# Expert loop: half-width hand-over of the expert output (evacuation, low part, scatter order) and a new place for one weight split per item

A Trainium2 kernel in raw Bass, reviewed for correctness before it was run.

## The reference

~~~python
import math
import jax, jax.numpy as jnp
from jax import lax
import numpy as np
D_MODEL = 1024
BATCH = 1
SEQ = 256
DEPTH = 2
BRANCH_WIDTH = 512
N_BRANCHES = 3
HEAD_DIM = 64
NSA_HEADS = BRANCH_WIDTH // HEAD_DIM
NSA_KV_GROUPS = 2
NSA_GROUP = NSA_HEADS // NSA_KV_GROUPS
NSA_WIDTH = NSA_HEADS * HEAD_DIM
CMP_LEN = 32
CMP_STRIDE = 16
SLC_BLOCK = 64
SLC_TOPN = 16
WINDOW = 512
CMP_HIDDEN = 256
Q_BLOCK = 128
CONV_WIDTH = BRANCH_WIDTH
CONV_K = 3
RET_HEADS = 4
RET_HEAD_DIM = BRANCH_WIDTH // RET_HEADS
RET_WIDTH = RET_HEADS * RET_HEAD_DIM
RET_CHUNK = 128
ROPE_BASE = 10000.0
D_FF = 3584
N_EXPERTS = 8
TOP_K = 2
N_DENSE = (DEPTH + 1) // 2
N_MOE = DEPTH // 2
LN_EPS = 1e-5
ALPHA = (2.0 * DEPTH) ** 0.25
BETA = (8.0 * DEPTH) ** -0.25
SPLIT_SIZES = (NSA_WIDTH, 6 * NSA_KV_GROUPS * HEAD_DIM, 3 * NSA_HEADS,
               CONV_WIDTH, CONV_WIDTH, CONV_WIDTH,
               RET_WIDTH, RET_WIDTH, RET_WIDTH, RET_WIDTH,
               N_BRANCHES * D_MODEL)
IN_COLS = sum(SPLIT_SIZES)
kernel_name = "hybrid_nsa_conv_retention_moe_deepnorm"
def split_points():
    pts, acc = [], 0
    for s in SPLIT_SIZES[:-1]:
        acc += s
        pts.append(acc)
    return pts
def layer_norm(x, g, b):
    xf = x.astype(jnp.float32)
    mu = xf.mean(-1, keepdims=True)
    var = jnp.square(xf - mu).mean(-1, keepdims=True)
    return ((xf - mu) * lax.rsqrt(var + LN_EPS)).astype(x.dtype) * g + b
def masked_softmax(s, mask):
    s = jnp.where(mask, s.astype(jnp.float32), -jnp.inf)
    m = jnp.max(s, axis=-1, keepdims=True)
    m = jnp.where(jnp.isfinite(m), m, 0.0)
    p = jnp.exp(s - m)
    return p / jnp.maximum(p.sum(-1, keepdims=True), 1e-30)
def nsa_compress(kv, pos, w1, b1, w2, b2):
    b, t, g, dh = kv.shape
    chunks = kv.reshape(b, t // CMP_STRIDE, CMP_STRIDE, g, dh)
    blocks = jnp.concatenate([chunks[:, :-1], chunks[:, 1:]], axis=2) + pos[:, None, :]
    nc = blocks.shape[1]
    flat = blocks.transpose(0, 1, 3, 2, 4).reshape(b, nc, g, CMP_LEN * dh)
    hid = jax.nn.gelu(flat @ w1 + b1)
    return hid @ w2 + b2
def nsa_attention(q, k_cmp, v_cmp, k_slc, v_slc, k_win, v_win, gates):
    b, t, h, dh = q.shape
    G, R = NSA_KV_GROUPS, NSA_GROUP
    qg = q.reshape(b, t, G, R, dh).transpose(0, 2, 3, 1, 4) * (dh ** -0.5)
    kc = k_cmp.transpose(0, 2, 1, 3)
    vc = v_cmp.transpose(0, 2, 1, 3)
    nc = kc.shape[2]
    n_sel = t // SLC_BLOCK
    topn = min(SLC_TOPN, n_sel)
    ratio = SLC_BLOCK // CMP_STRIDE
    ks = k_slc.transpose(0, 2, 1, 3).reshape(b, G, n_sel, SLC_BLOCK, dh)
    vs = v_slc.transpose(0, 2, 1, 3).reshape(b, G, n_sel, SLC_BLOCK, dh)
    pad_w = ((0, 0), (0, 0), (WINDOW, 0), (0, 0))
    kw = jnp.pad(k_win.transpose(0, 2, 1, 3), pad_w)
    vw = jnp.pad(v_win.transpose(0, 2, 1, 3), pad_w)
    cmp_end = jnp.arange(nc) * CMP_STRIDE + CMP_LEN - 1
    right_pad = ratio * (n_sel + 1) - 1 - nc
    b_idx = jnp.arange(b)[:, None, None, None]
    g_idx = jnp.arange(G)[None, :, None, None]
    j_blk = jnp.arange(n_sel)
    def block_fn(qb):
        q0 = qb * Q_BLOCK
        tq = q0 + jnp.arange(Q_BLOCK)
        qq = lax.dynamic_slice_in_dim(qg, q0, Q_BLOCK, axis=3)
        s_c = jnp.einsum('bgrqd,bgnd->bgrqn', qq, kc)
        p_c = masked_softmax(s_c, cmp_end[None, :] <= tq[:, None])
        o_c = jnp.einsum('bgrqn,bgnd->bgrqd', p_c.astype(vc.dtype), vc)
        p_grp = p_c.sum(axis=2)
        p_pad = jnp.pad(p_grp, ((0, 0), (0, 0), (0, 0), (1, right_pad)))
        P = p_pad.reshape(b, G, Q_BLOCK, n_sel + 1, ratio)
        score = (P[..., :n_sel, 0] + 2.0 * (P[..., :n_sel, 1] + P[..., :n_sel, 2] + P[..., :n_sel, 3])
                 + P[..., 1:, 0])
        cur = tq // SLC_BLOCK
        valid = j_blk[None, :] <= cur[:, None]
        forced = (j_blk[None, :] == 0) | (j_blk[None, :] == cur[:, None]) | (j_blk[None, :] == cur[:, None] - 1)
        score = jnp.where(forced, 1e9, score)
        score = jnp.where(valid, score, -1.0)
        _, idx = lax.top_k(score, topn)
        k_sel = ks[b_idx, g_idx, idx]
        v_sel = vs[b_idx, g_idx, idx]
        s_s = jnp.einsum('bgrqd,bgqnkd->bgrqnk', qq, k_sel).reshape(b, G, R, Q_BLOCK, -1)
        kpos_s = idx[..., None] * SLC_BLOCK + jnp.arange(SLC_BLOCK)
        m_s = (kpos_s <= tq[None, None, :, None, None]).reshape(b, G, 1, Q_BLOCK, -1)
        p_s = masked_softmax(s_s, m_s).reshape(b, G, R, Q_BLOCK, topn, SLC_BLOCK)
        o_s = jnp.einsum('bgrqnk,bgqnkd->bgrqd', p_s.astype(v_sel.dtype), v_sel)
        kwb = lax.dynamic_slice_in_dim(kw, q0, Q_BLOCK + WINDOW, axis=2)
        vwb = lax.dynamic_slice_in_dim(vw, q0, Q_BLOCK + WINDOW, axis=2)
        kpos_w = q0 - WINDOW + jnp.arange(Q_BLOCK + WINDOW)
        m_w = ((kpos_w[None, :] <= tq[:, None]) & (kpos_w[None, :] > tq[:, None] - WINDOW)
               & (kpos_w[None, :] >= 0))
        s_w = jnp.einsum('bgrqd,bgkd->bgrqk', qq, kwb)
        p_w = masked_softmax(s_w, m_w)
        o_w = jnp.einsum('bgrqk,bgkd->bgrqd', p_w.astype(vwb.dtype), vwb)
        return o_c, o_s, o_w
    o_c, o_s, o_w = lax.map(block_fn, jnp.arange(t // Q_BLOCK))
    def to_bthd(o):
        return o.transpose(1, 0, 4, 2, 3, 5).reshape(b, t, h, dh)
    y = gates[..., 0:1] * to_bthd(o_c) + gates[..., 1:2] * to_bthd(o_s) + gates[..., 2:3] * to_bthd(o_w)
    return y.reshape(b, t, h * dh)
def short_conv(bx, cx, hx, w_conv):
    u = cx * hx
    y = lax.conv_general_dilated(u, w_conv[:, None, :], window_strides=(1,), padding=((CONV_K - 1, 0),),
                                 dimension_numbers=('NWC', 'WIO', 'NWC'), feature_group_count=CONV_WIDTH)
    return bx * y
def rotary(x, pos):
    d = x.shape[-1]
    inv = ROPE_BASE ** (-jnp.arange(0, d, 2, dtype=jnp.float32) / d)
    ang = pos.astype(jnp.float32)[:, None] * inv[None, :]
    cos = jnp.cos(ang)[None, :, None, :].astype(x.dtype)
    sin = jnp.sin(ang)[None, :, None, :].astype(x.dtype)
    x1, x2 = x[..., : d // 2], x[..., d // 2:]
    return jnp.concatenate([x1 * cos - x2 * sin, x1 * sin + x2 * cos], axis=-1)
def retention(q, k, v):
    b, t, h, d = q.shape
    C = RET_CHUNK
    n = t // C
    log_g = jnp.log(1.0 - 2.0 ** (-5.0 - jnp.arange(h, dtype=jnp.float32)))
    idx = jnp.arange(C, dtype=jnp.float32)
    diff = idx[:, None] - idx[None, :]
    decay_in = jnp.where(diff >= 0, jnp.exp(log_g[:, None, None] * jnp.maximum(diff, 0.0)), 0.0)
    q_dec = jnp.exp(log_g[:, None] * (idx + 1.0))[None, :, :, None]
    k_dec = jnp.exp(log_g[:, None] * (C - 1.0 - idx))[None, :, :, None]
    chunk_dec = jnp.exp(log_g * C)[None, :, None, None]
    def chunks(a):
        return a.astype(jnp.float32).reshape(b, n, C, h, d).transpose(1, 0, 3, 2, 4)
    def step(state, inp):
        qi, ki, vi = inp
        inner = jnp.einsum('bhqd,bhkd->bhqk', qi, ki) * decay_in
        o = jnp.einsum('bhqk,bhkd->bhqd', inner, vi) + jnp.einsum('bhqd,bhde->bhqe', qi, state) * q_dec
        state = state * chunk_dec + jnp.einsum('bhkd,bhke->bhde', ki * k_dec, vi)
        return state, o
    state0 = jnp.zeros((b, h, d, d), jnp.float32)
    _, o = lax.scan(step, state0, (chunks(q), chunks(k), chunks(v)))
    return o.transpose(1, 0, 3, 2, 4).reshape(b, t, h, d).astype(q.dtype)
def group_norm(o, g, bias):
    of = o.astype(jnp.float32)
    mu = of.mean(-1, keepdims=True)
    var = jnp.square(of - mu).mean(-1, keepdims=True)
    y = ((of - mu) * lax.rsqrt(var + LN_EPS)).astype(o.dtype)
    return y.reshape(o.shape[0], o.shape[1], -1) * g + bias
def token_mixer(x, w_in, cmp_pos, cmp_w1, cmp_b1, cmp_w2, cmp_b2, conv_w, gn_g, gn_b, w_br, w_out):
    b, t, _ = x.shape
    hcat = x @ w_in
    (q, kv, ngate, cb, cc, ch, rq, rk, rv, rg, mgate) = jnp.split(hcat, split_points(), axis=-1)
    q = q.reshape(b, t, NSA_HEADS, HEAD_DIM)
    kv = kv.reshape(b, t, 3, 2, NSA_KV_GROUPS, HEAD_DIM)
    k_cmp = nsa_compress(kv[:, :, 0, 0], cmp_pos[0], cmp_w1[0], cmp_b1[0], cmp_w2[0], cmp_b2[0])
    v_cmp = nsa_compress(kv[:, :, 0, 1], cmp_pos[1], cmp_w1[1], cmp_b1[1], cmp_w2[1], cmp_b2[1])
    nsa_g = jax.nn.sigmoid(ngate).reshape(b, t, NSA_HEADS, 3)
    y_a = nsa_attention(q, k_cmp, v_cmp, kv[:, :, 1, 0], kv[:, :, 1, 1], kv[:, :, 2, 0], kv[:, :, 2, 1], nsa_g)
    y_b = short_conv(cb, cc, ch, conv_w)
    pos = jnp.arange(t)
    rq = rotary(rq.reshape(b, t, RET_HEADS, RET_HEAD_DIM), pos)
    rk = rotary(rk.reshape(b, t, RET_HEADS, RET_HEAD_DIM), pos) * (RET_HEAD_DIM ** -0.5)
    o_r = retention(rq, rk, rv.reshape(b, t, RET_HEADS, RET_HEAD_DIM))
    y_c = jax.nn.silu(rg) * group_norm(o_r, gn_g, gn_b)
    ys = jnp.stack([y_a, y_b, y_c], axis=2)
    proj = jnp.einsum('btcw,cwd->btcd', ys, w_br)
    gates = jax.nn.sigmoid(mgate).reshape(b, t, N_BRANCHES, D_MODEL)
    return jnp.sum(gates * proj, axis=2) @ w_out
def swiglu(x, w_gate, w_up, w_down):
    return (jax.nn.silu(x @ w_gate) * (x @ w_up)) @ w_down
def moe_swiglu(x, w_router, w_gate, w_up, w_down):
    logits = (x @ w_router).astype(jnp.float32)
    top_v, top_i = lax.top_k(logits, TOP_K)
    probs = jax.nn.softmax(top_v, axis=-1)
    combine = jnp.sum(jax.nn.one_hot(top_i, N_EXPERTS, dtype=jnp.float32) * probs[..., None], axis=-2)
    combine = combine.astype(x.dtype)
    out = jnp.zeros_like(x)
    for e in range(N_EXPERTS):
        out = out + combine[..., e:e + 1] * swiglu(x, w_gate[e], w_up[e], w_down[e])
    return out
def setup_inputs(seed: int = 0) -> dict:
    key = jax.random.key(seed)
    ks = jax.random.split(key, 24)
    f32 = jnp.float32
    def nrm(k, shape, scale):
        return jax.random.normal(k, shape, f32) * scale
    L = DEPTH
    return {
        "x": nrm(ks[0], (BATCH, SEQ, D_MODEL), 1.0),
        "w_in": nrm(ks[1], (L, D_MODEL, IN_COLS), D_MODEL ** -0.5),
        "cmp_pos": nrm(ks[2], (L, 2, CMP_LEN, HEAD_DIM), 0.1),
        "cmp_w1": nrm(ks[3], (L, 2, CMP_LEN * HEAD_DIM, CMP_HIDDEN), (CMP_LEN * HEAD_DIM) ** -0.5),
        "cmp_b1": nrm(ks[4], (L, 2, CMP_HIDDEN), 0.01),
        "cmp_w2": nrm(ks[5], (L, 2, CMP_HIDDEN, HEAD_DIM), CMP_HIDDEN ** -0.5),
        "cmp_b2": nrm(ks[6], (L, 2, HEAD_DIM), 0.01),
        "conv_w": nrm(ks[7], (L, CONV_K, CONV_WIDTH), CONV_K ** -0.5),
        "ret_gn_g": 1.0 + nrm(ks[8], (L, RET_WIDTH), 0.01),
        "ret_gn_b": nrm(ks[9], (L, RET_WIDTH), 0.01),
        "w_br": nrm(ks[10], (L, N_BRANCHES, BRANCH_WIDTH, D_MODEL), BETA * BRANCH_WIDTH ** -0.5),
        "w_out": nrm(ks[11], (L, D_MODEL, D_MODEL), BETA * D_MODEL ** -0.5),
        "ln1_g": 1.0 + nrm(ks[12], (L, D_MODEL), 0.01),
        "ln1_b": nrm(ks[13], (L, D_MODEL), 0.01),
        "ln2_g": 1.0 + nrm(ks[14], (L, D_MODEL), 0.01),
        "ln2_b": nrm(ks[15], (L, D_MODEL), 0.01),
        "ffn_gate": nrm(ks[16], (N_DENSE, D_MODEL, D_FF), D_MODEL ** -0.5),
        "ffn_up": nrm(ks[17], (N_DENSE, D_MODEL, D_FF), D_MODEL ** -0.5),
        "ffn_down": nrm(ks[18], (N_DENSE, D_FF, D_MODEL), BETA * D_FF ** -0.5),
        "moe_router": nrm(ks[19], (N_MOE, D_MODEL, N_EXPERTS), D_MODEL ** -0.5),
        "moe_gate": nrm(ks[20], (N_MOE, N_EXPERTS, D_MODEL, D_FF), D_MODEL ** -0.5),
        "moe_up": nrm(ks[21], (N_MOE, N_EXPERTS, D_MODEL, D_FF), D_MODEL ** -0.5),
        "moe_down": nrm(ks[22], (N_MOE, N_EXPERTS, D_FF, D_MODEL), BETA * D_FF ** -0.5),
    }
def reference(x, w_in, cmp_pos, cmp_w1, cmp_b1, cmp_w2, cmp_b2, conv_w, ret_gn_g, ret_gn_b, w_br, w_out,
              ln1_g, ln1_b, ln2_g, ln2_b, ffn_gate, ffn_up, ffn_down, moe_router, moe_gate, moe_up, moe_down):
    for l in range(DEPTH):
        m = token_mixer(x, w_in[l], cmp_pos[l], cmp_w1[l], cmp_b1[l], cmp_w2[l], cmp_b2[l], conv_w[l],
                        ret_gn_g[l], ret_gn_b[l], w_br[l], w_out[l])
        x = layer_norm(ALPHA * x + m, ln1_g[l], ln1_b[l])
        if l % 2 == 0:
            f = swiglu(x, ffn_gate[l // 2], ffn_up[l // 2], ffn_down[l // 2])
        else:
            f = moe_swiglu(x, moe_router[l // 2], moe_gate[l // 2], moe_up[l // 2], moe_down[l // 2])
        x = layer_norm(ALPHA * x + f, ln2_g[l], ln2_b[l])
    return x
_drawn_inputs = setup_inputs
def setup_inputs(seed=0):
    import zlib
    import numpy as np
    out = dict(_drawn_inputs(seed))
    spreads = {}
    factors = {'cmp_pos': 8.0,
     'cmp_b1': 41.564,
     'cmp_b2': 37.054,
     'ret_gn_g': 34.754,
     'ret_gn_b': 33.178,
     'ln1_g': 2.925,
     'ln2_g': 3.163,
     'ln2_b': 2.989,
     'ln1_b': 4.248}
    for name, (base, spread) in spreads.items():
        noise = np.random.default_rng([zlib.crc32(name.encode()), seed]).standard_normal(out[name].shape)
        drawn = base * np.exp(spread * noise) if base else spread * noise
        out[name] = __import__('jax').numpy.asarray(drawn.astype(out[name].dtype))
    for name, factor in factors.items():
        out[name] = (out[name] * factor).astype(out[name].dtype)
    return out
~~~

## The kernel before

This version passed the check below.

Parts that the change does not touch are left out, as marked.

~~~python
from contextlib import ExitStack
import numpy as np
import concourse.bass as bass
from concourse import mybir
F32 = mybir.dt.float32
F32R = mybir.dt.float32r
BF16 = mybir.dt.bfloat16
I32 = mybir.dt.int32
U32 = mybir.dt.uint32
ALU = mybir.AluOpType
ACT = mybir.ActivationFunctionType
AX_X = mybir.AxisListType.X
P = 128
D = 1024
T = 256
TT = T // P
L = 2
DK = D // P
WB = 512
DH = 64
NH = WB // DH
NG = 2
NR = NH // NG
CL, CS = 32, 16
NC = T // CS - 1
CH = 256
RH = 4
RD = WB // RH
FF = 3584
NB = FF // 512
NE = 8
NX = (2 * T) // (P + 1)
NI = NE + NX
EPS = 1e-5
ALPHA = (2.0 * L) ** 0.25
NEG = -1e30
assert T // 64 <= 16 and T <= 512
SUB = 2048
MIX = 46
FFN = 6 * NB
LAYER = MIX + FFN
MOE0 = LAYER + MIX
RING = 3
NEXT = (0, MIX, LAYER, MOE0)
NTILES = (MOE0 + NE * FFN) // 2
ITEM_TILES = FFN // 2
PA = (0, 1)
SB = 2
TB = 4
YB = 6
MB = 7
ZM = 79
NORM_BANKS = (0, 1, 6, 7)
SCATTER = (YB, MB, TB, TB + 1)
UNITS = (["act"] * 2 + ["dve"] + ["act"] + ["dve"] + ["act"] + ["act"] * 2 + ["dve"] * 2 + ["dve"] * 2
         + ["dve"] * 4 + ["act"] * 2 + ["act"] * 2 + (["act"] * 2 + ["dve"] * 2) * 6)
NU = len(UNITS)
U_CONV_C, U_CONV_H, U_CONV_B, U_RQ, U_RK, U_RV, U_RG, U_BR = 6, 8, 10, 12, 14, 16, 18, 20
STEPS = []
# ... lines 60 to 62 left out
NS = len(STEPS)
STEP0 = 10
RET0 = STEP0 + 2 * NS + 1
GROUP_ENDS = [j for j, s in enumerate(STEPS) if s[0] == "full" and s[3] == 1]
BRANCH0 = 24
OUT0 = 42
FIRST_BRANCH, MID_BRANCH, LAST_BRANCH = 0, 1, 2
C_ID, C_DEC, C_COS, C_SIN, C_IOTA, C_IOTA8, C_TRI8, C_VALID = 0, 128, 1152, 1408, 1664, 1792, 1800, 1864
C_ONES = C_VALID + TT * NC
C_W = C_ONES + NC
B_ID, B_MASK, B_CMP, B_LT, B_ONE = 0, 128, 384, 384 + TT * NC, 512 + TT * NC
B_W = B_ONE + 128
S_POS, S_B1, S_W2K, S_W2V, S_B2K, S_CONV, S_GNG, S_GNB, S_B2V = 0, 256, 260, 516, 644, 645, 657, 661, 665
S_W = S_B2V + DH
# ... lines 77 to 91 left out
def trunk(nc, wstream, x, consts, constb, small, ln, router, out):
    with ExitStack() as ctx:
        def sb(name, shape, dt=F32):
            return ctx.enter_context(nc.sbuf_tensor(name, shape, dt))
        def sem(name):
            return ctx.enter_context(nc.semaphore(name))
# ... lines 98 to 104 left out
        X = sb("X", [P, TT, D])
# ... lines 106 to 109 left out
        V = sb("V", [P, 2, TT, P])
# ... lines 111 to 119 left out
        G = sb("G", [P, 4, T])
# ... lines 121 to 144 left out
        PS = ctx.enter_context(nc.psum_tensor("PS", [P, 8, 512], F32))
# ... lines 146 to 219 left out
        def _(sp):
            sp.dma_start(X[:, :, :], x.rearrange("(t p) d -> p t d", p=P)).then_inc(x_in, 16)
            sp.dma_start(ident, consts[:, C_ID:C_ID + P]).then_inc(x_in, 16)
            for t in range(RING):
                sp.dma_start(raw[:, t], wstream[t]).then_inc(landed[t], 16)
                if t == 0:
                    sp.dma_start(cst[:, P:C_W], consts[:, P:C_W]).then_inc(const_in, 16)
                    sp.dma_start(cstf, constb).then_inc(const_in, 16)
                    sp.dma_start(sm[:, :, :], small.rearrange("l p c -> p l c")).then_inc(const_in, 16)
# ... lines 229 to 251 left out
        def _(pe):
# ... lines 253 to 307 left out
            def mixer(l):
                base = LAYER * l
                def unit_free(u):
                    if u >= 2:
                        w = UNITS[u - 2]
                        pe.wait_ge(act_free if w == "act" else dve_free,
                                   unit_count(NU - 1, w) * l + unit_count(u - 2, w))
                def proj(s, u):
# ... lines 316 to 466 left out
                def branch(s, b):
# ... lines 468 to 473 left out
                    for n in range(2):
# ... lines 475 to 477 left out
                        last = fm_unit(PA[(u + n) % 2], (base + s) % RING, (2 * n, 2 * n + 1), act_hi[:, slots],
                                       act_lo[:, slots], 4, 512)
                        last.then_inc(half_unit if n == 0 else sub_used, 1)
                def project_out(s):
                    def lhs(k, t):
# ... lines 483 to 538 left out
            def dense():
                f0 = MIX
                def up(b, s, which, first=False):
                    banks = (0, 1) if which == "gate" else (6, 7)
                    for n in range(2):
                        sub_ready(s + n)
                        if not first:
                            pe.wait_ge(silu_rdy if which == "gate" else hid_ff, b * 2 + (n - 1))
                        fm_unit(banks[n], (static[0] + n) % RING, (0, 1), xT_hi, xT_lo, DK,
                                2 * P).then_inc(sub_used, 1)
# ... lines 549 to 609 left out
            def experts():
# ... lines 611 to 629 left out
                def down(n, s, at, first, final):
                    pe.wait_ge(ehT_rdy, n + 1)
                    for h in range(2):
                        sub_ready(s + h)
                        tm_block([(SB + c, 0, 512 * c) for c in range(2)], (at + h) % RING, lhs_h,
                                 (2 * h, 2 * h + 1), 1024, first and h == 0, final and h == 1).then_inc(sub_used, 1)
                def slots_to_tokens(i):
                    pe.wait_ge(back_rdy, i + 1)
                    pe.wait_ge(acc_rdy, i * 4 + 3)
                    for t in range(TT):
                        last = nc.tensor.transpose(PS[:, MB, t * P:(t + 1) * P], back[:, t, :], ident)
                    last.then_inc(bt_ps, 1)
                def body(n, s, at, item=None):
                    first = item is not None
                    up(s, at)
                    if first:
                        slots_to_tokens(item)
                    pe.wait_ge(esilu_rdy, n + 1)
                    up_half(s + 2, at + 2, 0, 0)
                    hidden_transposes(n)
                    up_half(s + 3, at + 3, 0, 1)
                    down(n, s + 4, at + 4, first, False)
                def scatter(i):
                    pe.wait_ge(bt_rdy, i + 1)
                    pe.wait_ge(y_rdy, i + 1)
                    for n in range(4):
                        t, c = divmod(n, 2)
                        o, to, of = PS[:, SCATTER[n], :], backT[:, t * P:(t + 1) * P], slice(c * 512, (c + 1) * 512)
                        mm(o, to, y_hi[:, of], start=True, stop=False)
                        mm(o, to, y_lo[:, of], start=False, stop=True).then_inc(scat_ps, 1)
                with pe.Fori(0, n_items) as i:
                    s0 = i * FFN + MOE0
                    pe.wait_ge(xe_rdy, i * 2 + 2)
                    up_half(s0, MOE0, 0, 0)
                    up_half(s0 + 1, MOE0 + 1, 0, 1)
                    scatter(i)
                    body(i * NB, s0 + 2, MOE0 + 2, i)
                    with pe.Fori(1, NB - 1) as b:
                        body(i * NB + b, s0 + b * 6 + 2, MOE0 + 2)
                    n = i * NB + (NB - 1)
                    up(s0 + (FFN - 4), MOE0 + 2)
                    gather(i + 1, range(DK // 2))
                    hidden_transposes(n)
                    gather(i + 1, range(DK // 2, DK))
                    down(n, s0 + (FFN - 2), MOE0 + 4, False, True)
                pe.wait_ge(xe_rdy, n_items * 2 + 2)
                scatter(n_items)
            to_features(0)
            mixer(0)
            to_features(1)
            dense()
            to_features(2)
            mixer(1)
            to_features(3)
            router_logits()
            experts()
        @block.scalar
        def _(act):
            activate = nc.scalar.activation
            chain = Chain(act, act_chain)
            def split(at, k=0):
                if at % 2 == 0:
                    act.wait_ge(landed[at // 2 % RING], (k + (at // 6 + 1)) * 16)
                if at >= RING:
                    act.wait_ge(sub_used, k * 6 + (at - RING + 1))
                activate(w_hi[:, at % RING], raw_half(at // 2 % RING, at % 2), ACT.Copy).then_inc(hi_done, 1)
            def norm(n):
                for t in range(TT if n else 0):
                    act.wait_ge(var_rdy, TT * (n - 1) + t + 1)
                    activate(rstd[:, t:t + 1], mv[:, t, 1:2], ACT.Sqrt, bias=eps[:, :]).then_inc(std_rdy, 1)
                    if n < 4:
                        split(NEXT[n] - 2 + t + RING)
                if n == 3:
                    act.wait_ge(wr_in, 16)
                    activate(wr_hi, wr, ACT.Copy).then_inc(wr_hi_rdy, 1)
                if n < 4:
                    for b in range(4):
                        act.wait_ge(norm_ps, 4 * n + b + 1)
                        t, c = divmod(b, 2)
                        activate(xT_hi[:, 4 * c:4 * c + 4, t * P:(t + 1) * P],
                                 PS[:, NORM_BANKS[b], :].rearrange("p (k t) -> p k t", k=4),
                                 ACT.Copy).then_inc(xT_hi_rdy, 1)
            def load_norm(n):
                act.dma_start(lnp[:, :, :], ln[n - 1].partition_broadcast(P)).then_inc(lnp_in, 16)
            def mixer(l):
                base = LAYER * l
                def pa(u):
                    return PS[:, PA[u % 2], :].rearrange("p (c t) -> p c t", c=2)
                def after(s):
                    sub = OUT0 > s >= BRANCH0
                    if not (s in (0, 1, 2, 3, 7, 9, 10, 11, 15, 20, 21, 22, 23) or sub):
                        return
                    act.wait_ge(hi_done, base + s + RING)
                    act.wait_ge(sub_used, base + s + 1)
                    if s < 2:
                        activate(qT[:, 2 * s:2 * s + 2], pa(s), ACT.Copy).then_inc(act_free, 1)
                    elif s == 2:
                        for kv in range(2):
                            activate(zg_hi[:, 3 * kv + 2, :], sm[:, l, S_POS + kv * P:S_POS + (kv + 1) * P], ACT.Copy)
                        for g in range(NG):
                            for par in range(2):
                                last = activate(zg_hi[par * DH:(par + 1) * DH, g::3, :],
                                                pa(2)[g * DH:(g + 1) * DH, :, par::2], ACT.Copy)
                        last.then_inc(z_hi_rdy, 1)
                    elif s == 3:
                        for g in range(NG):
                            for half in range(2):
                                activate(kT[half * DH:(half + 1) * DH, 0, g, :], pa(3)[g * DH:(g + 1) * DH, 0, :],
                                         ACT.Copy)
                        activate(vT[:, 0, :], pa(3)[:, 1, :], ACT.Copy).then_inc(act_free, 1)
                    elif s == 9:
                        activate(ngT[:, :], pa(5)[0:3 * NH, 0, :], ACT.Tanh, scale=0.5).then_inc(act_free, 1)
                    elif s == 7:
                        activate(hid[0:ZM, :], PS[0:ZM, YB, :], ACT.Copy).then_inc(hid_rdy, 1)
                    elif s in (10, 11):
                        c = 2 * (s - 10)
                        activate(bufA[:, c:c + 2], pa(s), ACT.Copy).then_inc(act_free, 1)
                    elif s == 15:
                        act.wait_ge(dve_free, unit_count(NU - 1, "dve") * l + unit_count(U_CONV_B + 1, "dve"))
                        activate(act_hi[:, 0:4], bufC[:, :, :], ACT.Copy).then_inc(yB_hi, 1)
                    elif s in (20, 21):
                        c = 2 * (s - 20)
                        act.wait_ge(yB_lo, l + 1)
                        activate(rvT[:, c:c + 2], pa(s), ACT.Copy).then_inc(act_free, 1)
                    elif s in (22, 23):
                        c = 2 * (s - 22)
                        activate(rg[:, c:c + 2], pa(s), ACT.Copy).then_inc(act_free, 1)
                    else:
                        b, n = divmod(s - BRANCH0, 6)
                        if n in (2, 5):
                            if b == LAST_BRANCH:
                                merged_hi(n // 5)
                            return
                        u = U_BR + 8 * b + (n if n < 2 else n + 1)
                        c = 2 * (n % 3)
                        if s > BRANCH0 + 1:
                            last = U_BR + 8 * b + (-2 if n < 2 else 2) + c // 2
                            act.wait_ge(dve_free, unit_count(NU - 1, "dve") * l + unit_count(last, "dve"))
                        activate(G[:, c:c + 2], pa(u), ACT.Tanh, scale=0.5).then_inc(act_free, 1)
                def merged_hi(half):
                    for n in range(2):
                        act.wait_ge(m_rdy, 4 * l + 2 * half + n + 1)
                        c = 4 * half + 2 * n
                        s = (c + 4) % DK
                        activate(act_hi[:, s:s + 2], merged[:, c:c + 2], ACT.Copy, scale=0.5).then_inc(m_hi, 1)
                def exps(j):
                    kind, qt, g, a = STEPS[j]
                    act.wait_ge(max_rdy, NS * l + j + 1)
                    if kind == "cmp":
                        activate(cprob[:, :, :], cprob[:, :, :], ACT.Exp, scale=DH ** -0.5).then_inc(exp_rdy, 1)
                        return
                    if j:
# ... lines 782 to 787 left out
                def drain_transposes(j):
                    kind, qt, g, a = STEPS[j]
                    act.wait_ge(pt_ps, NS * l + j + 1)
                    if kind == "cmp":
                        activate(cprobT[0:NC, 0:512], PS[0:NC, TB, :], ACT.Copy).then_inc(ptA_rdy, 1)
                    else:
                        activate(probT[:, 0:512], PS[:, TB, :], ACT.Copy).then_inc(ptA_rdy, 1)
                def drain_group(j):
                    kind, qt, g, a = STEPS[j]
                    act.wait_ge(av_ps, 8 * l + sum(s[0] == "full" for s in STEPS[:j + 1]))
                    activate(act_hi[:, 4 + 2 * g:6 + 2 * g, qt * P:(qt + 1) * P],
                             PS[:, YB, 0:2 * P].rearrange("p (c t) -> p c t", c=2), ACT.Copy).then_inc(yA_hi, 1)
                def after_hidden():
                    act.wait_ge(hbias_rdy, l + 1)
# ... lines 802 to 807 left out
                for s in range(MIX):
                    after(s)
                    if s < MIX - 2:
                        split(base + s + RING)
                    if l == 1 and s == OUT0:
                        act.dma_start(wr, router).then_inc(wr_in, 16)
                    if s == 8:
                        after_hidden()
                    if s == 10:
                        act.wait_ge(vt_ps, l + 1)
                        activate(V[:, :, :, :].rearrange("p a t c -> p (a t c)"), PS[:, MB, :], ACT.Copy)
                        activate(gate[:, :, :].rearrange("p t c -> p (t c)"), PS[:, TB, 0:TT * 24], ACT.Copy,
                                 bias=0.5, scale=0.5).then_inc(v_rdy, 1)
                    if STEP0 - 1 <= s <= STEP0 + 2 * NS:
                        j, late = divmod(s + 1 - STEP0, 2)
                        if late:
                            if j - 1 in GROUP_ENDS:
# ... lines 825 to 829 left out
                    if s in (22, 24):
                        t = (s - 22) // 2
                        act.wait_ge(rvt_ps, TT * l + t + 1)
                        activate(rv[:, t, :], PS[:, MB, :], ACT.Copy).then_inc(rv_rdy, 1)
                    if s == RET0:
                        load_norm(2 * l + 1)
                    if s == RET0 + 1:
                        act.wait_ge(rs_ps, RH * (l + 1))
                        activate(rkT, rg[:, :, :], ACT.Tanh, scale=0.5).then_inc(tanh_rdy, 1)
                        act.wait_ge(gvar_rdy, l + 1)
                        activate(rstd[:, 0:8], mv[:, 0:8, 1], ACT.Sqrt, bias=eps[:, :]).then_inc(gstd_rdy, 1)
                    if s == RET0 + 3:
                        act.wait_ge(yC_rdy, l + 1)
                        activate(act_hi[:, 0:4], bufC[:, :, :], ACT.Copy).then_inc(yC_hi, 1)
            def dense():
                f0 = MIX
# ... lines 846 to 851 left out
                def hidden_half(b, n):
                    act.wait_ge(hid_ff, b * 2 + (n + 1))
                    activate(act_hi[:, 2 * n:2 * n + 2], hidden[:, 2 * n:2 * n + 2], ACT.Copy).then_inc(hT_hi_rdy, 1)
                def body(b, k, at):
                    for c in range(6):
# ... lines 857 to 868 left out
                    hidden_half(NB - 1, c)
                    split(f0 + FFN - 4 + c + RING)
            def experts():
                def gather(i):
                    for c in range(2):
                        act.wait_ge(gather_ps, i * 2 + (c + 1))
                        activate(xe_hi[:, 4 * c:4 * c + 4, :], PS[:, TB + c, :].rearrange("p (k t) -> p k t", k=4),
                                 ACT.Copy).then_inc(xe_hi_rdy, 1)
                def silu_block(n, s):
                    act.wait_ge(sub_used, s + 1)
                    activate(silu_e, PS[:, 0, :], ACT.Silu).then_inc(esilu_rdy, 1)
                def hidden_block(n):
                    act.wait_ge(et_ps, n + 1)
                    activate(hT_hi, PS[:, YB, :], ACT.Copy).then_inc(ehT_hi, 1)
                def body(n, k, s, item=None):
                    for c in range(6):
                        if c == 2:
                            if item is not None:
                                act.wait_ge(bt_ps, item + 1)
                                activate(backT, PS[:, MB, 0:T], ACT.Copy).then_inc(bt_rdy, 1)
                            hidden_block(n)
                        split(MOE0 + 2 + c + RING, k)
                        if c == 3:
                            silu_block(n + 1, s + c)
                activate(y_hi, cst[:, 0:D], ACT.Copy, scale=0.0).then_inc(y_hi_rdy, 1)
                gather(0)
                act.wait_ge(table_rdy, 1)
                n_items = act.value_load(table[0:1, NX + 1:NX + 2], min_val=NE, max_val=NI)
                activate(backT, cst[:, 0:T], ACT.Copy, scale=0.0).then_inc(bt_rdy, 1)
                with act.Fori(0, n_items) as i:
                    s0 = i * FFN + MOE0
                    split(MOE0 + RING, i * NB)
                    split(MOE0 + 1 + RING, i * NB)
                    silu_block(i * NB, s0 + 1)
                    body(i * NB, i * NB, s0 + 2, i)
                    with act.Fori(1, NB - 1) as b:
                        body(i * NB + b, i * NB + b, s0 + b * 6 + 2)
                    k = i * NB + (NB - 1)
                    split(MOE0 + 2 + RING, k)
                    split(MOE0 + 3 + RING, k)
                    hidden_block(k)
                    gather(i + 1)
                    split(MOE0 + 4 + RING, k)
                    split(MOE0 + 5 + RING, k)
                    act.wait_ge(sub_used, s0 + FFN)
                    activate(y_hi, PS[:, SB:SB + 2, :].rearrange("p a c -> p (a c)"), ACT.Copy).then_inc(y_hi_rdy, 1)
            act.wait_ge(const_rdy, 1)
            norm(0)
            for s in range(RING):
                split(s)
            act.wait_ge(const_in, 16 * 3)
            mixer(0)
            norm(1)
            act.wait_ge(norm_rdy, 2 * TT)
            load_norm(2)
            dense()
            norm(2)
            mixer(1)
            norm(3)
            act.wait_ge(norm_rdy, 2 * TT * 3)
            load_norm(4)
            act.wait_ge(log_ps, 1)
            activate(logT, PS[0:NE, 0, 0:T], ACT.Copy).then_inc(logT_rdy, 1)
            act.wait_ge(router_exp, 1)
            activate(route[:, 96:98], route[:, 98:100], ACT.Exp).then_inc(router_exped, 1)
            experts()
            norm(4)
            for t in range(TT):
                act.wait_ge(norm_rdy, 2 * TT * 3 + 2 * t + 2)
                act.dma_start(out[t * P:(t + 1) * P, :], X[:, t, :]).then_inc(out_dma, 16)
            act.wait_ge(out_dma, 16 * TT)
        @block.vector
        def _(dve):
            v = nc.vector
            chain = Chain(dve, dve_chain)
            def split(at, k=0):
                dve.wait_ge(hi_done, k * 6 + (at + 1))
                v.tensor_tensor(w_lo[:, at % RING], raw_half(at // 2 % RING, at % 2), w_hi[:, at % RING],
                                ALU.subtract).then_inc(lo_done, 1)
            def add_x(n, t, c):
                o = X[:, t, c * 512:(c + 1) * 512]
                return v.scalar_tensor_tensor(o, o, ALPHA, PS[:, SB + 2 * t + c, :], ALU.mult, ALU.add)
            def stats(n, t, c):
                src = X if n < 4 else acc
                return v.bn_stats(bst[:, 2 * t + c, :], src[:, t, c * 512:(c + 1) * 512])
            def norm_tokens(n, t):
                halves = (0, 1) if n % 2 == 0 else (1,)
                if n < 4:
                    if t == 0:
                        dve.wait_ge(tok_ps, n)
                    else:
                        dve.wait_ge(sub_used, NEXT[n])
                    for c in halves:
                        last = add_x(n, t, c)
                    chain.link(last)
                src = X if n < 4 else acc
                for c in halves:
                    last = stats(n, t, c)
# ... lines 967 to 969 left out
                chain.link(v.reciprocal(rstd[:, t:t + 1], rstd[:, t:t + 1]))
                dve.wait_ge(lnp_in, 16 * n)
                cs = [slice(c * 512, (c + 1) * 512) for c in range(2)]
                for c in cs:
                    last = v.scalar_tensor_tensor(X[:, t, c], src[:, t, c], mv[:, t, 0:1], lnp[:, 0, c],
                                                  ALU.subtract, ALU.mult)
                chain.link(last)
                for c in cs:
                    v.scalar_tensor_tensor(X[:, t, c], X[:, t, c], rstd[:, t:t + 1], lnp[:, 1, c], ALU.mult,
                                           ALU.add).then_inc(norm_rdy, 1)
            def norm(n):
                for t in range(TT if n else 0):
                    norm_tokens(n, t)
                if n == 3:
                    dve.wait_ge(wr_hi_rdy, 1)
                    v.tensor_tensor(wr_lo, wr, wr_hi, ALU.subtract).then_inc(wr_rdy, 1)
                if n < 4:
                    for b in range(4):
                        t, c = divmod(b, 2)
                        dve.wait_ge(xT_hi_rdy, 4 * n + b + 1)
                        at = (slice(None), slice(4 * c, 4 * c + 4), slice(t * P, (t + 1) * P))
                        v.tensor_tensor(xT_lo[at], PS[:, NORM_BANKS[b], :].rearrange("p (k t) -> p k t", k=4),
                                        xT_hi[at], ALU.subtract).then_inc(xT_rdy, 1)
                    if n:
                        for t in range(2):
                            split(NEXT[n] - 2 + t + RING)
            def mixer(l):
                base = LAYER * l
                def pa(u):
                    return PS[:, PA[u % 2], :].rearrange("p (c t) -> p c t", c=2)
                def conv(k):
                    for c in range(4):
                        w = sm[:, l, S_CONV + 4 * k + c:S_CONV + 4 * k + c + 1]
                        if k == 2:
                            last = v.tensor_scalar(bufC[:, c, :], bufB[:, c, 2:T + 2], w, None, ALU.mult)
                        else:
                            last = v.scalar_tensor_tensor(bufC[:, c, :], bufB[:, c, k:T + k], w, bufC[:, c, :],
                                                          ALU.mult, ALU.add)
                    chain.link(last)
                def rotary(dst, u):
                    cos = cosT.unsqueeze(1).broadcast_to([P, 2, T])
                    sin = sinT.unsqueeze(1).broadcast_to([P, 2, T])
                    v.tensor_tensor(dst, pa(u), cos, ALU.mult)
                    v.tensor_tensor(tmp[0:64], pa(u)[64:128], sin[64:128], ALU.mult)
                    v.tensor_tensor(tmp[64:128], pa(u)[0:64], sin[0:64], ALU.mult).then_inc(dve_free, 1)
                    dve.wait_ge(dve_free, unit_count(NU - 1, "dve") * l + unit_count(u, "dve"))
                    v.tensor_tensor(dst, dst, tmp[:, :, :], ALU.add).then_inc(rot_rdy, 1)
                def gated(u, b, c):
                    g = G[:, c % 4:c % 4 + 2]
# ... lines 1019 to 1025 left out
                    if b == LAST_BRANCH:
                        v.tensor_tensor(o, o, tmp[:, :, :], ALU.add).then_inc(m_rdy, 1)
                        dve.wait_ge(m_rdy, 4 * l + c // 2 + 1)
                    else:
                        chain.link(v.tensor_tensor(o, o, tmp[:, :, :], ALU.add))
                def after(s):
# ... lines 1032 to 1044 left out
                    if s == 2:
                        dve.wait_ge(z_hi_rdy, l + 1)
                        for kv in range(2):
                            v.tensor_tensor(zg_lo[:, 3 * kv + 2, :], sm[:, l, S_POS + kv * P:S_POS + (kv + 1) * P],
                                            zg_hi[:, 3 * kv + 2, :], ALU.subtract)
                        for g in range(NG):
                            for par in range(2):
                                q = slice(par * DH, (par + 1) * DH)
                                last = v.tensor_tensor(zg_lo[q, g::3, :], pa(2)[g * DH:(g + 1) * DH, :, par::2],
                                                       zg_hi[q, g::3, :], ALU.subtract)
                        last.then_inc(dve_free, 1)
                    elif s == 8:
# ... lines 1057 to 1069 left out
                    elif s in (14, 15):
# ... lines 1071 to 1073 left out
                        if s == 15:
                            dve.wait_ge(yB_hi, l + 1)
                            v.tensor_tensor(act_lo[:, 0:4], bufC[:, :, :], act_hi[:, 0:4],
                                            ALU.subtract).then_inc(yB_lo, 1)
                    elif s in (16, 17):
                        rotary(rqT[:, 2 * (s - 16):2 * (s - 16) + 2], s - 4)
                    elif s in (18, 19):
                        rotary(rkT[:, 2 * (s - 18):2 * (s - 18) + 2], s - 4)
                    elif BRANCH0 <= s < OUT0:
# ... lines 1083 to 1094 left out
                        if b == LAST_BRANCH:
                            for m in range(2):
# ... lines 1097 to 1099 left out
                                v.scalar_tensor_tensor(act_lo[:, q:q + 2], merged[:, c:c + 2], 0.5,
                                                       act_hi[:, q:q + 2], ALU.mult, ALU.subtract).then_inc(m_lo, 1)
                def maxima(j):
                    kind, qt, g, a = STEPS[j]
                    dve.wait_ge(s_ps, NS * l + j + 1)
                    if kind == "cmp":
# ... lines 1106 to 1109 left out
                        v.tensor_tensor(cprob[:, :, :].rearrange("p (b i) n -> p b i n", b=2), s,
                                        top.unsqueeze(3).broadcast_to([P, 2, NH // 2, NC]),
                                        ALU.subtract).then_inc(max_rdy, 1)
                        return
                    w = (qt + 1) * P
# ... lines 1115 to 1154 left out
                def drain_group(j):
# ... lines 1156 to 1158 left out
                    v.tensor_tensor(act_lo[at], PS[:, YB, 0:2 * P].rearrange("p (c t) -> p c t", c=2), act_hi[at],
                                    ALU.subtract).then_inc(yA_lo, 1)
                def decayed(h):
                    dve.wait_ge(rs_ps, RH * l + h + 1)
# ... lines 1163 to 1192 left out
                def retained_lower():
                    dve.wait_ge(yC_hi, l + 1)
                    v.tensor_tensor(act_lo[:, 0:4], bufC[:, :, :], act_hi[:, 0:4], ALU.subtract).then_inc(yC_lo, 1)
                for s in range(MIX):
                    after(s)
# ... lines 1198 to 1238 left out
            def dense():
                f0 = MIX
                def hidden_half(b, s, n):
# ... lines 1242 to 1246 left out
                    v.tensor_tensor(act_lo[:, 2 * n:2 * n + 2], hidden[:, 2 * n:2 * n + 2], act_hi[:, 2 * n:2 * n + 2],
                                    ALU.subtract).then_inc(hT_rdy, 1)
                def body(b, k, at):
                    for c in range(6):
# ... lines 1251 to 1261 left out
            def routing():
# ... lines 1263 to 1284 left out
                v.tensor_tensor(ch, m1, m2, ALU.add)
                v.tensor_tensor(route[:, 98:100], mx[:, :, 1], mx[:, :, 0], ALU.subtract).then_inc(router_exp, 1)
                dve.wait_ge(router_exped, 1)
                e, s, p1, p2 = (route[:, a:a + 2] for a in (96, 100, 102, 104))
# ... lines 1289 to 1317 left out
                for t in range(TT):
                    for n, of in enumerate((past, wgt)):
                        last = v.tensor_tensor(chosen[n][:, t], sel, of[:, t, :].unsqueeze(1).broadcast_to([P, NX, NE]),
                                               ALU.mult)
                link(last)
# ... lines 1323 to 1339 left out
            def gather(i):
                for c in range(2):
                    dve.wait_ge(xe_hi_rdy, i * 2 + (c + 1))
                    v.tensor_tensor(xe_lo[:, 4 * c:4 * c + 4, :], PS[:, TB + c, :].rearrange("p (k t) -> p k t", k=4),
                                    xe_hi[:, 4 * c:4 * c + 4, :], ALU.subtract).then_inc(xe_rdy, 1)
            def experts():
                n_items = dve.value_load(table[0:1, NX + 1:NX + 2], min_val=NE, max_val=NI)
                def hidden_block(n, s):
                    dve.wait_ge(sub_used, s + 1)
                    dve.wait_ge(esilu_rdy, n + 1)
                    v.tensor_tensor(hidden_e, PS[:, 1, :], silu_e, ALU.mult).then_inc(ehid_rdy, 1)
                def lower(n):
                    dve.wait_ge(ehT_hi, n + 1)
                    v.tensor_tensor(hT_lo, PS[:, YB, :], hT_hi, ALU.subtract).then_inc(ehT_rdy, 1)
                def body(n, k, s, item=None):
                    for c in range(6):
                        if c == 1:
                            hidden_block(n, s + 1)
                        if c == 2:
                            lower(n)
                        if c == 3 and item is not None:
                            add_scattered(item, (2, 3))
                        split(MOE0 + 2 + c + RING, k)
                def add_scattered(i, ns):
                    for n in ns:
                        t, c = divmod(n, 2)
                        dve.wait_ge(scat_ps, i * 4 + (n + 1))
                        o = acc[:, t, c * 512:(c + 1) * 512]
                        if n == 0:
                            dve.wait_ge(acc_rdy, i * 4 + 1)
                        v.scalar_tensor_tensor(o, PS[:, SCATTER[n], :], wts[:, t, bass.ds(i, 1)], o, ALU.mult,
                                               ALU.add).then_inc(acc_rdy, 1)
                def lower_y(i):
                    dve.wait_ge(y_hi_rdy, i + 1)
                    v.tensor_tensor(y_lo, PS[:, SB:SB + 2, :].rearrange("p a c -> p (a c)"), y_hi,
                                    ALU.subtract).then_inc(y_rdy, 1)
                dve.wait_ge(y_hi_rdy, 1)
                v.tensor_copy(y_lo, y_hi).then_inc(y_rdy, 1)
                with dve.Fori(0, n_items) as i:
                    s0 = i * FFN + MOE0
                    for t in range(TT):
                        last = v.tensor_scalar(back[:, t, :], iota, slots[:, t, bass.ds(i, 1)], None, ALU.is_equal)
                    last.then_inc(back_rdy, 1)
                    dve.wait_ge(gather_ps, i * 2 + 2)
                    picks(i + 1)
                    split(MOE0 + RING, i * NB)
                    add_scattered(i, (0, 1))
                    split(MOE0 + 1 + RING, i * NB)
                    body(i * NB, i * NB, s0 + 2, i)
                    with dve.Fori(1, NB - 1) as b:
                        body(i * NB + b, i * NB + b, s0 + b * 6 + 2)
                    k = i * NB + (NB - 1)
                    hidden_block(k, s0 + (FFN - 3))
                    split(MOE0 + 2 + RING, k)
                    lower(k)
                    split(MOE0 + 3 + RING, k)
                    gather(i + 1)
                    split(MOE0 + 4 + RING, k)
                    split(MOE0 + 5 + RING, k)
                    lower_y(i + 1)
                add_scattered(n_items, range(4))
                dve.wait_ge(acc_rdy, n_items * 4 + 5)
            v.memset(bufB[:, :, 0:2], 0.0)
            v.memset(eps[:, :], EPS).then_inc(const_rdy, 1)
            norm(0)
            split(0)
            split(1)
            dve.wait_ge(const_in, 16 * 3)
            v.tensor_copy(cb[:, :], cstf).then_inc(const_rdy, 1)
            split(2)
            mixer(0)
            norm(1)
            dense()
            norm(2)
            mixer(1)
            norm(3)
            routing()
            experts()
            norm(4)
def host_layout(a):
    def rows(w, k):
        return w.reshape(k, P, -1).transpose(1, 0, 2)
    def cut(w, k):
# ... lines 1423 to 1460 left out
    stream[:len(head)] = head
    assert len(head) == MOE0 // 2
    t = len(head)
    def wide(w):
# ... lines 1465 to 1500 left out
def constants():
# ... lines 1502 to 1512 left out
    c[:, C_COS:C_COS + T] = np.tile(np.cos(ang), (2, 1))
# ... lines 1514 to 1528 left out
def kernel(**inputs):
# ... lines 1530 to 1538 left out
    aps = [nc.dram_tensor(n, v.shape, F32, kind="ExternalInput").ap() for n, v in arrays.items()]
    out = nc.dram_tensor("out", (T, D), F32, kind="ExternalOutput").ap()
# ... lines 1541 to 1544 left out
~~~

## The change

The tail of each expert item is shortened. The down-projection result is evacuated in two 512-column halves, so VectorE can form the low part of one half while ScalarE copies the other, and TensorE can start scattering the first half before the second is ready. The scatter order therefore becomes column-half outer, token-tile inner. The weight split that stood just before the evacuation moves to the head of the next trip, which also removes one unneeded split after the last item.

~~~diff
--- before.py
+++ after.py
@@ -650,11 +650,12 @@
                     up_half(s + 3, at + 3, 0, 1)
                     down(n, s + 4, at + 4, first, False)
                 def scatter(i):
                     pe.wait_ge(bt_rdy, i + 1)
-                    pe.wait_ge(y_rdy, i + 1)
                     for n in range(4):
-                        t, c = divmod(n, 2)
+                        c, t = divmod(n, 2)
+                        if t == 0:
+                            pe.wait_ge(y_rdy, i * 2 + (c + 1))
                         o, to, of = PS[:, SCATTER[n], :], backT[:, t * P:(t + 1) * P], slice(c * 512, (c + 1) * 512)
                         mm(o, to, y_hi[:, of], start=True, stop=False)
                         mm(o, to, y_lo[:, of], start=False, stop=True).then_inc(scat_ps, 1)
                 with pe.Fori(0, n_items) as i:
@@ -696,9 +697,9 @@
             def norm(n):
                 for t in range(TT if n else 0):
                     act.wait_ge(var_rdy, TT * (n - 1) + t + 1)
                     activate(rstd[:, t:t + 1], mv[:, t, 1:2], ACT.Sqrt, bias=eps[:, :]).then_inc(std_rdy, 1)
-                    if n < 4:
+                    if n < 3 or (n == 3 and t == 0):
                         split(NEXT[n] - 2 + t + RING)
                 if n == 3:
                     act.wait_ge(wr_in, 16)
                     activate(wr_hi, wr, ACT.Copy).then_inc(wr_hi_rdy, 1)
@@ -889,15 +890,16 @@
                             hidden_block(n)
                         split(MOE0 + 2 + c + RING, k)
                         if c == 3:
                             silu_block(n + 1, s + c)
-                activate(y_hi, cst[:, 0:D], ACT.Copy, scale=0.0).then_inc(y_hi_rdy, 1)
+                activate(y_hi, cst[:, 0:D], ACT.Copy, scale=0.0).then_inc(y_hi_rdy, 2)
                 gather(0)
                 act.wait_ge(table_rdy, 1)
                 n_items = act.value_load(table[0:1, NX + 1:NX + 2], min_val=NE, max_val=NI)
                 activate(backT, cst[:, 0:T], ACT.Copy, scale=0.0).then_inc(bt_rdy, 1)
                 with act.Fori(0, n_items) as i:
                     s0 = i * FFN + MOE0
+                    split(MOE0 - 1 + RING, i * NB)
                     split(MOE0 + RING, i * NB)
                     split(MOE0 + 1 + RING, i * NB)
                     silu_block(i * NB, s0 + 1)
                     body(i * NB, i * NB, s0 + 2, i)
@@ -908,11 +910,11 @@
                     split(MOE0 + 3 + RING, k)
                     hidden_block(k)
                     gather(i + 1)
                     split(MOE0 + 4 + RING, k)
-                    split(MOE0 + 5 + RING, k)
                     act.wait_ge(sub_used, s0 + FFN)
-                    activate(y_hi, PS[:, SB:SB + 2, :].rearrange("p a c -> p (a c)"), ACT.Copy).then_inc(y_hi_rdy, 1)
+                    for c in range(2):
+                        activate(y_hi[:, c * 512:(c + 1) * 512], PS[:, SB + c, :], ACT.Copy).then_inc(y_hi_rdy, 1)
             act.wait_ge(const_rdy, 1)
             norm(0)
             for s in range(RING):
                 split(s)
@@ -990,9 +992,9 @@
                         at = (slice(None), slice(4 * c, 4 * c + 4), slice(t * P, (t + 1) * P))
                         v.tensor_tensor(xT_lo[at], PS[:, NORM_BANKS[b], :].rearrange("p (k t) -> p k t", k=4),
                                         xT_hi[at], ALU.subtract).then_inc(xT_rdy, 1)
                     if n:
-                        for t in range(2):
+                        for t in range(2 if n < 3 else 1):
                             split(NEXT[n] - 2 + t + RING)
             def mixer(l):
                 base = LAYER * l
                 def pa(u):
@@ -1361,28 +1363,30 @@
                             add_scattered(item, (2, 3))
                         split(MOE0 + 2 + c + RING, k)
                 def add_scattered(i, ns):
                     for n in ns:
-                        t, c = divmod(n, 2)
+                        c, t = divmod(n, 2)
                         dve.wait_ge(scat_ps, i * 4 + (n + 1))
                         o = acc[:, t, c * 512:(c + 1) * 512]
                         if n == 0:
                             dve.wait_ge(acc_rdy, i * 4 + 1)
                         v.scalar_tensor_tensor(o, PS[:, SCATTER[n], :], wts[:, t, bass.ds(i, 1)], o, ALU.mult,
                                                ALU.add).then_inc(acc_rdy, 1)
                 def lower_y(i):
-                    dve.wait_ge(y_hi_rdy, i + 1)
-                    v.tensor_tensor(y_lo, PS[:, SB:SB + 2, :].rearrange("p a c -> p (a c)"), y_hi,
-                                    ALU.subtract).then_inc(y_rdy, 1)
-                dve.wait_ge(y_hi_rdy, 1)
-                v.tensor_copy(y_lo, y_hi).then_inc(y_rdy, 1)
+                    for c in range(2):
+                        dve.wait_ge(y_hi_rdy, i * 2 + (c + 1))
+                        of = slice(c * 512, (c + 1) * 512)
+                        v.tensor_tensor(y_lo[:, of], PS[:, SB + c, :], y_hi[:, of], ALU.subtract).then_inc(y_rdy, 1)
+                dve.wait_ge(y_hi_rdy, 2)
+                v.tensor_copy(y_lo, y_hi).then_inc(y_rdy, 2)
                 with dve.Fori(0, n_items) as i:
                     s0 = i * FFN + MOE0
                     for t in range(TT):
                         last = v.tensor_scalar(back[:, t, :], iota, slots[:, t, bass.ds(i, 1)], None, ALU.is_equal)
                     last.then_inc(back_rdy, 1)
                     dve.wait_ge(gather_ps, i * 2 + 2)
                     picks(i + 1)
+                    split(MOE0 - 1 + RING, i * NB)
                     split(MOE0 + RING, i * NB)
                     add_scattered(i, (0, 1))
                     split(MOE0 + 1 + RING, i * NB)
                     body(i * NB, i * NB, s0 + 2, i)
@@ -1394,9 +1398,8 @@
                     lower(k)
                     split(MOE0 + 3 + RING, k)
                     gather(i + 1)
                     split(MOE0 + 4 + RING, k)
-                    split(MOE0 + 5 + RING, k)
                     lower_y(i + 1)
                 add_scattered(n_items, range(4))
                 dve.wait_ge(acc_rdy, n_items * 4 + 5)
             v.memset(bufB[:, :, 0:2], 0.0)
~~~

## The check

The check is the build for the chip, then a run in the instruction-level simulator with its race detector on. The run must end, and the outputs must be finite and agree with the reference within bounds. The ways it can end:

A. it passes
B. a data race: two accesses to the same memory (SBUF, PSUM or DRAM) that nothing orders, a PSUM bank conflict among them
C. a semaphore race: a wait that different increments can meet, or an increment or clear that is not ordered with a wait and can change what the wait sees
D. deadlock or hang: instructions wait on each other for ever, whether the build finds the cycle, the simulator stops, or the run times out
E. NaN or inf turns up in an output or on the way
F. wrong values: finite, but they differ from the reference by more than the check allows
G. a read of memory that was never written or still holds another tile's data, or an access out of bounds
H. the build refuses the kernel: no space, an operand or instruction that the hardware rules do not allow, or a check of the builder such as low-precision accumulation
I. the chip stops the program with an error

## The review, before the run

**Moved split, indices.** `MOE0` is 134, `FFN` 42, `NB` 7. The removed `split(MOE0 + 5 + RING, k)` with k = 7i+6 is sub 142+42i+36 = 136+42(i+1). The new `split(MOE0 - 1 + RING, i * NB)` is sub 136+42i.
- mixer(1) ends at sub 134, and norm(3) now does only sub 135 on both engines (`n == 3 and t == 0`; `range(2 if n < 3 else 1)`).
- Trip 0 then starts at 136, and a trip ends at 135+42(i+1). No sub is skipped or doubled, and ACT and DVE keep the same order for `hi_done`.

**Its waits.** Tile 68+21i sits in slot 2 and is load number 23+7i there, which matches `(k + (at // 6 + 1)) * 16`. The `sub_used` bound is 134+42i, the end of the previous item. PE needs only subs 134+42i and 135+42i before `scatter(i)`, and both were split in the previous trip (for trip 0, before the loop), so there is no cycle.

**Loader at the end.** The SP code is not shown.
- Total `lo_done` falls from 137+42n to 136+42n.
- A tile needs both halves of its predecessor, so it should wait on an even count. Any wait the old version met is then at most 136+42n and is still met.
- One prefetched tile may stay unread, which is harmless.

**Ordering lost in norm(3).** ACT no longer waits `sub_used` ≥ 134 itself before writing `wr_hi`. DVE waits `sub_used` ≥ `NEXT[3]` for t = 1 before raising `var_rdy`, and ACT waits for that `var_rdy`. The order still holds.

**y_hi_rdy.** It starts at 2 and gains two per trip. `lower_y(i+1)` waits 2(i+1)+1 and 2(i+1)+2, which are exactly the two half copies of trip i. The initial `tensor_copy` waits for 2.

**y_rdy.** It starts at 2 and gains two per trip. `scatter(i)` waits 2i+1 at n = 0 and 2i+2 at n = 2. Trip 0 and the final `scatter(n_items)` also match. Each semaphore has one producing engine.

**y_hi and y_lo reuse.** ACT overwrites `y_hi` after `sub_used` ≥ s0+FFN, which follows `scatter(i)` on PE. DVE overwrites `y_lo` after `y_hi_rdy`. Both are safe.

**Banks 2 and 3.**
- DVE reads bank 2 only after ACT has finished with it, while ACT reads bank 3. These are different banks, so they do not collide under the Trainium skill's PSUM page.
- The next `down` writes them after the full scatter, hence after the 2i+2 wait, which covers both DVE reads and, through them, both ACT reads.

**Scatter banks 6, 7, 4, 5.** Bank still follows n.
- Bank 6 was released by `ehT_rdy` and bank 7 by `bt_rdy`.
- Banks 4 and 5 were released by `xe_rdy`.
- `slots_to_tokens` waits `acc_rdy` ≥ 4i+3, which still means n = 0 and 1 were read, so bank 7 is free. The earlier start of n = 0 and 1 meets no late reader.

**Mapping.** PE and DVE both use `c, t = divmod(n, 2)`. The backT tile, y columns, `wts[:, t]` and `acc[:, t, c]` agree. Each acc block is touched once per item, and n = 0 waits for all four of the previous item.

**Shapes and numerics.** All slices are [128, 512], and `PS[:, SB + c, :]` is one bank. Arithmetic per element and accumulation order are unchanged. No new memory is read.

**Least trust.** `.then_inc(y_hi_rdy, 2)` and `.then_inc(y_rdy, 2)` add 2 from a compute instruction, while every other compute increment shown adds 1. The Trainium skill's overview states increments of 1 for compute semaphores. A builder that enforces this would refuse the kernel, but no shown rule or tool message says it does, and DMAs already pass an explicit amount. The unseen loader comes second.

Chances: A 86%, B 3%, C 2%, D 3%, E 0.5%, F 1%, G 0.5%, H 3.5%, I 0.5%.

Forecast: A

## The result

The version failed with a semaphore race.

~~~text
SemaphoreRace: The program ends on core 0 but no engine of the core is ordered after these semaphore increments. Wait for each on core 0 before the program ends (a plain Pool drain also waits for Pool's own DMAs):
  semaphore $102 landed2: SP (I-217) (incremented it to 1264)
~~~

## The repair

A later version passed the same check. Against the failing version:

~~~diff
--- before.py
+++ after.py
@@ -240,20 +240,19 @@
             extra = sp.value_load(table[0:1, NX:NX + 1], min_val=0, max_val=NX)
             with sp.If(extra > 0):
                 with sp.Fori(0, extra) as i:
                     e = sp.value_load(table[0:1, bass.ds(i, 1)], min_val=0, max_val=NE - 1)
                     with sp.Fori(0, ITEM_TILES // RING) as b:
                         for c in range(RING):
                             t = e * ITEM_TILES + b * RING + (MOE0 // 2 + c)
                             tile((NTILES + c) % RING, wstream[bass.ds(t, 1)].rearrange("a p c -> (a p) c"),
                                  i * ITEM_TILES + b * RING + (NTILES + c))
-            for c in range(2):
-                tile((NTILES + c) % RING, wstream[c], extra * ITEM_TILES + (NTILES + c))
+            tile(NTILES % RING, wstream[0], extra * ITEM_TILES + NTILES)
         @block.tensor
         def _(pe):
             mm = nc.tensor.matmul
             def sub_ready(s):
                 pe.wait_ge(lo_done, s + 1)
             def fm_unit(bank, slot, chunks, rhs_hi, rhs_lo, nk, cols, middle=None):
                 for n, c in enumerate(chunks):
                     if n and middle:
                         middle()
~~~

## Why

**The fault.** The change removes the only wait for the last weight tile, while SP still loads that tile. `split(MOE0 + 5 + RING, k)` is deleted from the end of the expert trip on ScalarE. `split(MOE0 - 1 + RING, i * NB)` is added at the head of the trip. For every trip but the last, the next trip's head makes up for the deleted line. After the last trip no head follows.

**The numbers.** `MOE0` is 134, `FFN` 42, `NB` 7, `RING` 3. `NTILES` is (134 + 8·42)/2 = 235, so `NTILES % RING` is 1. A tile holds two subs, and tile t goes to slot t % 3.

SP's closing lines in the failing version are:

`for c in range(2):`
`tile((NTILES + c) % RING, wstream[c], extra * ITEM_TILES + (NTILES + c))`

With `extra` = 0 they load tile 235 into slot 1 and tile 236 into slot 2. Slot 2 receives tiles 2, 5, 8 and so on, so tile 236 is its 79th load. At 16 per load that makes 79·16 = 1264, the value in the message. It also shows that `extra` was 0 and eight items ran, since each further item would add 7·16 = 112.

**Before the change.** The last split of trip i = 7 had at = 142 and k = 55, which is sub 6·55 + 142 = 472, the first half of tile 236. As `at` is even, ScalarE executed `act.wait_ge(landed[at // 2 % RING], (k + (at // 6 + 1)) * 16)`. Here that is `landed[2]`, (55 + 24)·16 = 1264: exactly the wait that orders an engine after the load.

**After the change.** The last split of the last trip is `split(MOE0 + 4 + RING, k)`, sub 471, the second half of tile 235. The moved split reaches only sub 136 + 42·7 = 430 in the last trip. No split touches tile 236, so no wait for `landed[2]` at 1264 is executed. The program ends with that DMA's increment ordered before nothing, and the checker says so.

The same holds for any `extra`. The last load is tile 236 + 21·extra, and the last split is sub 471 + 42·extra, in tile 235 + 21·extra. Values other than 0 were not run.

**The repair.** One line replaces the two-trip loop: `tile(NTILES % RING, wstream[0], extra * ITEM_TILES + NTILES)`. Only tile 235 + 21·extra is still loaded. For eight items its first half is sub 470 (at = 140, k = 55), whose split waits for `landed[1]` at 1264, so its completion is awaited.

This cures the fault rather than silencing the check. The unawaited DMA no longer exists, and nothing had used its data. TensorE's last sub is 469, and even the old split of sub 472 fed no matmul.

Keeping the load and waiting for it before the program ends should also satisfy the message (not run).

**Not involved.** The half-width evacuation, the new scatter order, the two-per-trip `y_hi_rdy` and `y_rdy` and the `.then_inc(..., 2)` forms have nothing to do with it. The shortened norm(3) splits belong to the same move, but sub 136, which they drop, is split at the head of the first trip. The repair leaves all of these as they were, and that version passed.

**Not settled.** The message does not say when the load landed relative to the program's end.

## On a chip

The outputs of this run would not suffer, since by the code nothing reads the last tile. If the load were still in flight at the end, its data and increments could land in SBUF and in a semaphore that a later program uses, and the Trainium skill's "DMA: Bandwidth & Descriptors" asks that a DMA semaphore be 0 at first use. How likely that is rests on nothing shown: tile 233, which the load overwrites, has both halves split well before the output DMAs that the program does wait for, but SP's own wait before the load is not printed.

## The review in hindsight

The step that went wrong is "One prefetched tile may stay unread, which is harmless." The unread tile was found, but it was assumed, without asking who waits for its completion, that an unread load costs nothing. The only wait for it was inside the deleted split.

The review had already counted that split as "136+42(i+1)", which is 472 for the eighth item. That is even, so `if at % 2 == 0:` makes it carry a `landed` wait. Under "Its waits" only the moved split was checked, not the wait that vanishes on the last trip.

The loader's own lines were not needed. The old kernel passed while waiting for `landed[2]` at 1264, so SP had to load that tile, and the diff changes nothing on SP. The kernel's closing `act.wait_ge(out_dma, 16 * TT)` shows the habit of awaiting DMAs before the end.

The loader was ranked second in "Least trust", behind the increments of 2, which the later version still carries and which passed. C was given 2%. The counts for `y_hi_rdy`, `y_rdy` and the banks are sound.

## What to carry to other kernels

When a consumer step moves from the end of a loop trip to the head of the next, the last trip loses it, so count again what the producer still issues. A prefetched DMA that nobody reads may also be a DMA that nobody waits for, and this checker refuses a program that ends with no engine of the core ordered after its increment. For each DMA semaphore, compare the final value the loader produces with the largest value any wait asks for, and cut the surplus load or wait for it.
